# A change to a kernel

A Trainium2 kernel in Tile. Each change is traced through the code before it is run; then its result is given, and at the end why.

## The inputs

From the reference program:

~~~python
D_MODEL = 1024
BATCH = 1
SEQ = 512
DEPTH = 1
D_CONV = D_MODEL // 2
CONV_WIDTH = 31
GROUP_DIM = 64
N_HEADS = 8
N_KV_HEADS = 2
HEAD_DIM = 64
D_ATTN = N_HEADS * HEAD_DIM
D_KV = N_KV_HEADS * HEAD_DIM
WINDOW = 128
BLOCK = 128
D_IN = 2 * D_CONV + D_ATTN + 2 * D_KV
N_GROUPS = 4
EXPERTS_PER_GROUP = 8
N_EXPERTS = N_GROUPS * EXPERTS_PER_GROUP
TOP_K = 2
D_EXPERT = D_MODEL // 4
ALPHA = (2.0 * DEPTH) ** 0.25
BETA = (8.0 * DEPTH) ** -0.25
EPS = 1e-5
NEG_INF = -1e30
kernel_name = "hymba_conformer_swa_sink_hmoe_deepnorm_adaln"
_drawn_inputs = setup_inputs
def setup_inputs(seed: int = 0) -> dict:
    key = jax.random.key(seed)
    ks = jax.random.split(key, 32)
    L, D = DEPTH, D_MODEL
    nrm = lambda k, shp, s: jax.random.normal(k, shp, jnp.float32) * s
    col_scale = jnp.concatenate([
        jnp.full((2 * D_CONV,), BETA), jnp.ones((D_ATTN + D_KV,)), jnp.full((D_KV,), BETA)])
    return {
        "x": nrm(ks[0], (BATCH, SEQ, D), 1.0),
        "c": nrm(ks[1], (BATCH, D), 1.0),
        "w_ada": nrm(ks[2], (L, D, 6 * D), 0.5 * D ** -0.5),
        "b_ada": nrm(ks[3], (L, 6 * D), 0.02),
        "w_in": nrm(ks[4], (L, D, D_IN), D ** -0.5) * col_scale,
        "b_in": nrm(ks[5], (L, D_IN), 0.02),
        "conv_w": nrm(ks[6], (L, CONV_WIDTH, D_CONV), CONV_WIDTH ** -0.5),
        "conv_b": nrm(ks[7], (L, D_CONV), 0.02),
        "conv_ln_g": 1.0 + nrm(ks[8], (L, D_CONV), 0.02),
        "conv_ln_b": nrm(ks[9], (L, D_CONV), 0.02),
        "conv_out_g": 1.0 + nrm(ks[10], (L, D_CONV), 0.02),
        "sinks": nrm(ks[11], (L, N_HEADS), 0.5),
        "attn_out_g": 1.0 + nrm(ks[12], (L, D_ATTN), 0.02),
        "w_out": nrm(ks[13], (L, D_CONV + D_ATTN, D), (D_CONV + D_ATTN) ** -0.5 * BETA),
        "b_out": nrm(ks[14], (L, D), 0.02),
        "ln1_g": 1.0 + nrm(ks[15], (L, D), 0.02),
        "ln1_b": nrm(ks[16], (L, D), 0.02),
        "w_router_group": nrm(ks[17], (L, D, N_GROUPS), D ** -0.5),
        "b_router_group": nrm(ks[18], (L, N_GROUPS), 0.01),
        "w_router_expert": nrm(ks[19], (L, D, N_EXPERTS), D ** -0.5),
        "b_router_expert": nrm(ks[20], (L, N_EXPERTS), 0.01),
        "w_gate": nrm(ks[21], (L, N_EXPERTS, D, D_EXPERT), D ** -0.5 * BETA),
        "w_up": nrm(ks[22], (L, N_EXPERTS, D, D_EXPERT), D ** -0.5 * BETA),
        "w_down": nrm(ks[23], (L, N_EXPERTS, D_EXPERT, D), D_EXPERT ** -0.5 * BETA),
        "ln2_g": 1.0 + nrm(ks[24], (L, D), 0.02),
        "ln2_b": nrm(ks[25], (L, D), 0.02),
    }
def setup_inputs(seed=0):
    import zlib
    import numpy as np
    out = dict(_drawn_inputs(seed))
    spreads = {}
    factors = {'b_ada': 4.806,
     'b_in': 5.545,
     'conv_b': 7.882,
     'conv_ln_g': 8.0,
     'conv_ln_b': 8.0,
     'conv_out_g': 8.0,
     'sinks': 8.0,
     'attn_out_g': 8.0,
     'b_out': 8.0,
     'ln1_g': 2.848,
     'ln1_b': 2.85,
     'w_router_group': 4.556,
     'b_router_group': 8.0,
     'w_router_expert': 4.519,
     'b_router_expert': 8.0,
     'w_gate': 4.15,
     'w_up': 3.991,
     'w_down': 4.012,
     'ln2_g': 2.859,
     'ln2_b': 2.806}
    for name, (base, spread) in spreads.items():
        noise = np.random.default_rng([zlib.crc32(name.encode()), seed]).standard_normal(out[name].shape)
        drawn = base * np.exp(spread * noise) if base else spread * noise
        out[name] = __import__('jax').numpy.asarray(drawn.astype(out[name].dtype))
    for name, factor in factors.items():
        out[name] = (out[name] * factor).astype(out[name].dtype)
    return out
~~~

## The kernel

This version passes the check below. Parts that the changes do not touch are left out, as marked.

~~~python
from contextlib import ExitStack
import concourse.bass as bass
import concourse.tile as tile
from concourse import mybir
from concourse.masks import make_identity
from concourse._compat import with_exitstack
F32 = mybir.dt.float32
F32R = mybir.dt.float32r
BF = mybir.dt.bfloat16
F16 = mybir.dt.float16
I32 = mybir.dt.int32
U32 = mybir.dt.uint32
AF = mybir.ActivationFunctionType
ALU = mybir.AluOpType
ET = mybir.EngineType
AX = mybir.AxisListType
P = 128
SEQ = 512
D = 1024
NB = 4
KD = 8
NE = 32
FE = 256
DC = 512
TAPS = 31
ALPHA = 2.0 ** 0.25
# ... lines 27 to 30 left out
def hymba_block(ctx, tc, x, c, w_ada, b_ada, w_in, b_in, conv_w, conv_b, conv_ln_g, conv_ln_b,
                conv_out_g, sinks, attn_out_g, w_out, b_out, ln1_g, ln1_b, w_rg, b_rg, w_re, b_re,
                w_gate, w_up, w_down, ln2_g, ln2_b, out, dbg=None):
    nc = tc.nc
    x, out = x[0], out[0]
    w_ada, b_ada, w_in, w_out = w_ada[0], b_ada[0], w_in[0], w_out[0]
    w_gate, w_up, w_down = w_gate[0], w_up[0], w_down[0]
    dbg = dbg or {}
    def pool(name, bufs=1, **kw):
# ... lines 40 to 46 stand in the diff
    mid = ExitStack()
    pm_ = mid.enter_context(tc.tile_pool(name="mid", bufs=1))
    p1 = ExitStack()
    ph = p1.enter_context(tc.tile_pool(name="ph", bufs=1, side="right"))
    pc1 = p1.enter_context(tc.tile_pool(name="cst1", bufs=1, side="right"))
    inp = ExitStack()
    pi = inp.enter_context(tc.tile_pool(name="inp", bufs=1, side="right"))
    def psA(name):
        return ps.tile([P, 512], F32, tag="A", name=name, bufs=4)
    def psB(name):
        return ps.tile([P, 512], F32, tag="B", name=name, bufs=2)
    def pstp(name):
        return ps.tile([P, 512], F32, tag="tp", name=name, bufs=2)
    def w4(name, dt=F32):
        return pr.tile([P, D], dt, tag="w4", name=name, bufs=4)
    def k2(name, dt=F32):
        return ph.tile([P, 512], dt, tag="k2", name=name, bufs=3)
    def bcast(ap, n):
        return bass.AP(tensor=ap.tensor, offset=ap.offset, ap=[[0, n]] + [list(a) for a in ap.ap])
    V, S, G = nc.vector, nc.scalar, nc.gpsimd
    class InOrder:
        def matmul(self, *a, **kw):
            return tc.keep_in_program_order(nc.tensor.matmul(*a, **kw))
        def transpose(self, *a, **kw):
            return tc.keep_in_program_order(nc.tensor.transpose(*a, **kw))
    T = InOrder()
    class Ring:
        def __init__(self, chunks):
            self.ck, self.n, self.todo, self.out, self.end = chunks, len(chunks), [], 0, 0
        def push(self, key, load):
            self.todo.append((key, load))
            self.pump()
        def pump(self):
# ... lines 80 to 86 stand in the diff
            self.end += n
            self.pump()
    ck = {}
    RW, RS = Ring((0, 1, 2)), Ring((4, 5, 6, 3, 7))
# ... lines 91 to 97 stand in the diff
    nrow = [0]
    small_loads = []
    def later_load(dst, src):
        small_loads.append((dst, src))
    def some(n):
        for _ in range(min(n, len(small_loads))):
            nc.sync.dma_start(*small_loads.pop(0))
    def stage_rows(key, src, n):
        r = nrow[0]
        rows[key] = r
        nrow[0] += n
        later_load(stg[r:r + n, :], src)
# ... lines 110 to 115 left out
    for key, src in (("bq", b_in[0, 1024:1536]), ("ag", attn_out_g[0])):
        r = nrow[0]
        rows[key] = r
        nrow[0] += 4
        later_load(stg[r:r + 4, :].rearrange("j (s c) -> j s c", s=2), src.rearrange("(s j c) -> j s c", s=2, j=4))
    cws = k2("cws")[0:TAPS, :]
    later_load(cws, conv_w[0])
    bm = pc1.tile([P, 2, 512], F32, tag="bm", name="bm")
    G.memset(bm, 0.0)
# ... lines 125 to 140 left out
    def load_ada0(i, h):
        def go(t):
            src = w_ada[4 * h * P:4 * (h + 1) * P, 0:2048].rearrange("(kk p) (v q n) -> p kk v q n", kk=4, v=2, q=4)
# ... lines 144 to 149 left out
    def load_in(c0, c1=None):
# ... lines 151 to 160 left out
    def load_quarter(i):
        cs = slice(i * 256, (i + 1) * 256)
# ... lines 163 to 177 left out
    ident = cst.tile([P, P], F32, name="ident")
# ... lines 179 to 187 left out
    gsc = pc1.tile([P, 1], F32, name="gsc")
    V.memset(gsc, 1.0)
    V.memset(gsc[0:64, :], 1.0 / ALPHA)
    on512 = pc1.tile([P, P], F32, name="on512")
    V.memset(on512, 1.0 / DC)
    onesb = pc1.tile([P, P], BF, name="onesb")
    V.memset(onesb, 1.0)
    triu = pc1.tile([P, P], BF, name="triu")
    G.affine_select(out=triu, in_=onesb, pattern=[[1, P]], compare_op=ALU.is_gt, fill=0.0,
                    base=0, channel_multiplier=-1)
    maskf = k2("maskf")[:, 0:256]
    V.memset(maskf, 0.0)
    G.affine_select(out=maskf[:, 0:128], in_=maskf[:, 0:128], pattern=[[1, P]],
                    compare_op=ALU.is_gt, fill=BIGN, base=0, channel_multiplier=-1)
    G.affine_select(out=maskf[:, 128:256], in_=maskf[:, 128:256], pattern=[[-1, P]],
                    compare_op=ALU.is_ge, fill=BIGN, base=0, channel_multiplier=1)
    maskb = pc1.tile([P, 256], BF, name="maskb")
    G.tensor_copy(maskb, maskf)
    iota1 = cst.tile([P, 800], F16, name="iota1")
    G.iota(iota1, pattern=[[1, 800]], base=0, channel_multiplier=0, allow_small_or_imprecise_dtypes=True)
    iota0 = pc1.tile([P, 32], F32, name="iota0")
    G.iota(iota0, pattern=[[1, 32]], base=0, channel_multiplier=0, allow_small_or_imprecise_dtypes=True)
    epst = pc1.tile([P, 1], F32, name="epst")
    V.memset(epst, EPS)
    mhalf = cst.tile([P, 1], F32, name="mhalf")
# ... lines 213 to 219 stand in the diff
    V.tensor_copy(colc, tp[:, 0:24])
    sil = pc1.tile([P, KD], F32, name="sil")
    S.activation(sil, colc[:, 0:KD], AF.Sigmoid)
    V.tensor_mul(sil, sil, colc[:, 0:KD])
    crep = pc1.tile([P, KD, 32], F32, tag="crep", name="crep")
    V.tensor_copy(crep, sil[:, :, None].to_broadcast([P, KD, 32]))
    bsc1 = pc1.tile([P, KD], F32, name="bsc1")
    V.tensor_scalar(bsc1, colc[:, 16:24], 1.0, None, op0=ALU.add)
    col = pc1.tile([P, 64], F32, name="col")
    cw = pc1.tile([P, NB, 32], F32, name="cw")
    def C(key, i=0, n=1):
        r = rows[key] + i
        return col[:, r:r + n]
    def columns():
        tp = pstp("tp_stg")
        T.transpose(tp[:, 0:64], stg, ident[0:64, 0:64])
        V.tensor_copy(col, tp[:, 0:64])
        tp = pstp("tp_cw")
        for g in range(4):
            T.transpose(tp[:, g * 32:g * 32 + TAPS], cws[:, g * P:(g + 1) * P], ident[:TAPS, :TAPS])
        V.tensor_copy(cw[:, :, 0:TAPS], tp[:, :P].rearrange("p (g t) -> p g t", t=32)[:, :, 0:TAPS])
    xT = ph.tile([P, KD, SEQ], F32, tag="b16", name="xT", bufs=1)
    def x_t(k):
        tp = pstp("tp_x")
        for b in range(NB):
            T.transpose(tp[:, b * P:(b + 1) * P], xacc[:, b, k * P:(k + 1) * P], ident)
        (V.tensor_copy if k % 2 else S.copy)(xT[:, k, :], tp)
    def ada0(acc, i, h):
        t = ck["a0", i, h].rearrange("p (kk n) -> p kk n", kk=4)
        for j in range(4):
            T.matmul(acc[j * 32:(j + 1) * 32, :], crep[:, 4 * h + j, :], t[:, j, :], start=h == 0, stop=h == 1,
                     tile_position=(0, j * 32))
# ... lines 252 to 254 left out
    def finish0(acc, i):
        ms = pi.tile([P, 512], F32, tag="ms0", name="ms0")
        V.tensor_copy(ms, acc)
        pc = pstp("pc0")[:, 0:4]
# ... lines 259 to 286 left out
    def split(u, a):
# ... lines 288 to 291 left out
        for i, src in enumerate(srcs):
            cs = slice(i * w, (i + 1) * w)
# ... lines 294 to 299 left out
    def split4(u, i):
        src = units[u][1]()[0][:, 2 * i:2 * i + 2, :]
# ... lines 302 to 342 left out
    held = {}
    def post_ua(g, acc):
        held[g] = acc
    def post_ub(g, acc):
        sg = pm_.tile([P, 512], F32, tag="sg", name="sg", bufs=2)
        S.activation(sg, acc, AF.Sigmoid, bias=C("bu", 4 + g))
# ... lines 349 to 358 left out
        S.activation(kT, acc, AF.Identity, bias=C("bkv", 0))
    def post_v(acc):
        vT = pm_.tile([P, 512], F32, tag="sg", name="vT", bufs=2)
        S.activation(vT, acc, AF.Identity, bias=C("bkv", 1))
        held["v"] = vT
        RW.done()
    def v_t():
        tp = pstp("tp_v")
# ... lines 367 to 464 left out
    T = nc.tensor
# ... lines 466 to 481 left out
    pr0 = rws.enter_context(tc.tile_pool(name="rows0", bufs=1, side="right", reuse_waits="tile"))
    row = {}
    att = ExitStack()
    pa_ = att.enter_context(tc.tile_pool(name="att", bufs=1, reuse_waits="tile"))
    def load_wo(o):
        def go(t):
# ... lines 488 to 490 left out
            else:
                wv = w_out[512:1024, :].rearrange("(s j c) n -> s c j n", s=2, j=4)
# ... lines 493 to 504 left out
        S.activation(rt, rt, AF.Exp, scale=-0.5)
# ... lines 506 to 548 left out
        V.scalar_tensor_tensor(rs, rs, EPS, rs, op0=ALU.mult, op1=ALU.mult)
    def weights_t(b):
        k0 = keys(b)[0]
        ex = st_[b, "ex"]
        for kt in range(k0, 2):
            for s in range(2):
                tp = pstp("tp_p")
# ... lines 556 to 599 left out
    def conv_var():
        pv = pstp("lnv")
# ... lines 602 to 607 left out
    def conv_silu():
        for g in range(4):
            S.activation(y[:, g, :], y[:, g, :], AF.Silu, bias=C("cbb", g), scale=C("cg", g))
    def conv_squares():
        for g in range(4):
            S.activation(vp[:, g, 0:512], y[:, g, :], AF.Square)
# ... lines 614 to 616 left out
    def conv_rms():
        pms = []
        for g in range(4):
            pms.append(psA("rm"))
            T.matmul(pms[g], bd, vp[:, g, 0:512], start=True, stop=True)
        for g in range(4):
            rt = rstd(pms[g], "rtr")
            V.scalar_tensor_tensor(y[:, g, :], y[:, g, :], C("cog", g), rt, op0=ALU.mult, op1=ALU.mult)
# ... lines 625 to 633 stand in the diff
    step(1)
    v_t()
    side = [
        lambda: fill(5, 99),
        lambda: (fill(99, 99), denominators(0)),
        lambda: (conv_sum(y, G), step(2), weights_t(0), conv_mean(), conv_centre()),
        lambda: (conv_squares(), values(0), denominators(1), conv_var()),
        lambda: (weights_t(1), att_rms(0), conv_scale()),
        lambda: (step(99), values(1), conv_silu(), exp_table(), att_out(0)),
    ]
    for t in range(6):
        exponentials(*divmod(t, 2))
        side[t]()
# ... lines 647 to 655 stand in the diff
    rws4 = cst.tile([16, P], F32, name="rws4")
    for i, src in enumerate((flat[1, 1024:2048], ln1_b[0])):
        nc.sync.dma_start(rws4[8 * i:8 * i + 8, :], src.rearrange("(k p) -> k p", p=P))
    sh2 = pc1.tile([P, KD], F32, name="sh2")
    sc2 = pc1.tile([P, KD], F32, name="sc2")
    nc.sync.dma_start(sh2, flat[0, 1024:2048].rearrange("(p k) -> p k", k=KD))
    nc.sync.dma_start(sc2, flat[1, 0:1024].rearrange("(p k) -> p k", k=KD))
    Gc = cst.tile([P, KD], F32, name="Gc")
    Bc = cst.tile([P, KD], F32, name="Bc")
    csb = pc1.tile([P, 40], F32, name="csb")
    V.tensor_scalar(sc2, sc2, 1.0, None, op0=ALU.add)
# ... lines 667 to 669 left out
    def router_rows():
        pl = pstp("tp_rb")
        for i, c_ in enumerate((Bc, Gc)):
            for k in range(KD):
                T.matmul(pl[0:1, i * 40:(i + 1) * 40], c_[:, k:k + 1], wr[:, k, :], start=k == 0, stop=k == KD - 1)
        rw2 = pc1.tile([1, 80], F32, name="rw2")
        V.tensor_scalar(rw2, pl[0:1, 0:80], float(DC), None, op0=ALU.mult)
        return rw2
    def router_bias(rw2):
        pl = pstp("tp_rc")
# ... lines 680 to 682 left out
        V.tensor_mul(wr, wr, Gc[:, :, None].to_broadcast([P, KD, 40]))
# ... lines 684 to 693 left out
    row["bo"] = pc1.tile([P, D], F32, tag="bm", name="rbo")
    nc.sync.dma_start(row["bo"], bcast(b_out[0], P))
    for o in (2, 3, 0, 1):
        t = ck["wo", o].rearrange("p (k n) -> p k n", k=2)
        G.tensor_tensor(t, t, row["g1"][:, None, :].to_broadcast([P, 2, D]), op=ALU.mult)
    G.tensor_tensor(row["bo"], row["bo"], row["g1"], op=ALU.mult)
    for b in range(NB):
        G.tensor_tensor(xacc[:, b, :], xacc[:, b, :], row["bo"], op=ALU.add)
    row["lg"] = pr0.tile([P, D], F32, tag="rw", name="rlg")
    nc.sync.dma_start(row["lg"], bcast(ln1_g[0], P))
# ... lines 704 to 733 stand in the diff
    sx = {}
    def oproj(b, hf, mids={}):
        if hf == 0:
            sx[b, "st"] = small("st", 12)
            sx[b, "xh"] = pr.tile([P, D], F32, name=f"xh{b}")
        po = psA("po")
        for i, k in enumerate([4, 5, 6, 7, 0, 1, 2, 3]):
            if i in mids:
                mids[i]()
            T.matmul(po.rearrange("t (c k) -> t c k", k=4), y[:, k, b * P:(b + 1) * P], wo[k][:, :, 4 * hf:4 * hf + 4],
                     start=i == 0, stop=i == KD - 1)
        xv = sx[b, "xh"].rearrange("t (k p) -> t p k", p=P)[:, :, 4 * hf:4 * hf + 4]
        tv = xacc[:, b, :].rearrange("t (p k) -> t p k", k=KD)[:, :, 4 * hf:4 * hf + 4]
        V.tensor_tensor(xv, po.rearrange("t (c k) -> t c k", k=4), tv, op=ALU.add)
        V.bn_stats(sx[b, "st"][:, hf * 6:(hf + 1) * 6], sx[b, "xh"][:, hf * 512:(hf + 1) * 512])
    def moments(b):
# ... lines 750 to 752 left out
        V.tensor_scalar(ve, mv[:, 1:2], EPS / ALPHA ** 2, None, op0=ALU.add)
        rst = small(f"rst{b}", 1)
        G.tensor_tensor(rst, ve, mhalf, op=ALU.pow)
        nmr = small("nmr", 1)
        V.scalar_tensor_tensor(nmr, mv[:, 0:1], -1.0, rst, op0=ALU.mult, op1=ALU.mult)
        lgb = small(f"lgb{b}", 40)
        V.scalar_tensor_tensor(lgb, csb, nmr, brb, op0=ALU.mult, op1=ALU.add)
        sx[b, "n"] = rst, nmr, lgb
    def normal(b):
        xh = sx[b, "xh"]
        S.activation(xh, xh, AF.Identity, bias=sx[b, "n"][1], scale=sx[b, "n"][0])
        nc.sync.dma_start(xhd[b * P:(b + 1) * P, :], xh)
    def residual1(b):
# ... lines 766 to 771 stand in the diff
            sx[b, "xhT"] = pr.tile([P, KD, P], F32, tag="xhT", name="xhT")
        tp = pstp("tp_h")
        for q in range(4):
            T.transpose(tp[:, q * P:(q + 1) * P], xh[:, (4 * hf + q) * P:(4 * hf + q + 1) * P], ident)
        S.copy(sx[b, "xhT"][:, 4 * hf:4 * hf + 4, :].rearrange("p k t -> p (k t)"), tp)
    def logits(b, ks=range(KD)):
        for k in ks:
            T.matmul(pls[:, b, :], sx[b, "xhT"][:, k, :], wr[:, k, :], start=k == 0, stop=k == KD - 1)
    rt_ = {}
    def choose(bs):
# ... lines 782 to 784 left out
        for i, b in enumerate(bs):
            V.scalar_tensor_tensor(lg[:, i, :], pls[:, b, :], sx[b, "n"][0], sx[b, "n"][2], op0=ALU.mult, op1=ALU.add)
# ... lines 787 to 795 left out
        V.tensor_tensor(om, iota0[:, None, 0:4].to_broadcast([P, n, 4]), gf[:, :, None].to_broadcast([P, n, 4]),
# ... lines 797 to 826 left out
    def first_slots(bs):
# ... lines 828 to 835 left out
        R = R32[:, 2 * b0:2 * (b0 + n), :]
# ... lines 837 to 862 left out
    def tables(b):
        L = pr.tile([P, 2, 32], F32, tag="L", name="L", bufs=2)
# ... lines 865 to 872 left out
    def first_rows(bs):
        n = len(bs)
        cs = slice(2 * bs[0], 2 * (bs[0] + n))
# ... lines 876 to 887 left out
    rtt = pc1.tile([P, D], F32, tag="bm", name="rtt")
    OH = rtt[:, 0:512].rearrange("p (b s) -> p b s", b=NB)
    Eall = rtt[:, 512:768].rearrange("p (c e) -> p c e", e=32)
    R32 = rtt[:, 768:1024].rearrange("p (c e) -> p c e", e=32)
    Ltok = pc1.tile([P, KD, 32], F32, tag="crep", name="Ltok")
    rkall = pr.tile([P, 2 * NB], F32, name="rkall")
    oproj(0, 0)
    att_out(2)
    psm = psB("psm")
    prk = psm[:, 0:128].rearrange("p (b e) -> p b e", b=NB)
    pcn = psm[:, 128:160]
    pls = psm[:, 192:352].rearrange("p (b c) -> p b c", b=NB)
# ... lines 900 to 908 left out
        if b >= 0:
            slots0([b])
            done[b]()
    for b in range(1, NB):
        if b > 1:
# ... lines 914 to 920 stand in the diff
        exps(b - 1)
        oproj(b, 1, {1: lambda: tabs(b - 2), 4: lambda: transposed(b, 0), 6: lambda: (
            rank([b - 1]), first_slots([b - 1]), first_rows([b - 1]), logits(b, range(4)) if b == NB - 1 else None)})
        if b == 1:
            att_rms(3)
            att_out(3)
# ... lines 927 to 936 stand in the diff
    gather0(0, range(4, KD))
# ... lines 938 to 943 stand in the diff
    gather0(2, range(4, KD))
    exps(3)
    S.preload_act_table_set("silu_and_others")
    first_slots([3])
    first_rows([3])
    gates([2])
    gather0(3)
    xt0 = cst.tile([P, KD, P], F32, name="xt0")
    for k in range(KD):
        src = xg0[k // 4][:, (k % 4) * P:(k % 4 + 1) * P]
        if k < 4:
# ... lines 955 to 963 stand in the diff
    gu0 = psA("gu0")
# ... lines 965 to 971 stand in the diff
    tabs(3)
# ... lines 973 to 994 stand in the diff
    V.tensor_scalar(kf, pcn, 32.5, None, op0=ALU.is_gt)
    for lim in (160.5, 288.5, 416.5):
        V.scalar_tensor_tensor(kf, pcn, lim, kf, op0=ALU.is_gt, op1=ALU.add)
    X = cst.tile([P, 5, 8], F32, name="X")
    V.memset(X[:, 0, :], 0.0)
    for j in range(4):
        V.tensor_add(X[:, j + 1, :], X[:, j, :], kf[:, 8 * j:8 * j + 8])
    xe_ = k2("xe")[:, 0:256].rearrange("p (c e) -> p c e", c=8)
    V.tensor_mul(xe_, Eall, X[:, 0:4, :].rearrange("p j q -> p (j q)")[:, None, :].to_broadcast([P, 8, 32]))
    rq = cst.tile([P, 8], F32, name="rq")
    V.tensor_reduce(rq, xe_, axis=AX.X, op=ALU.add)
    V.scalar_tensor_tensor(rq, rkall, 31.5, rq, op0=ALU.is_gt, op1=ALU.mult)
    V.scalar_tensor_tensor(rq, rq, 128.0, rkall, op0=ALU.mult, op1=ALU.add)
    Eq = k2("Eq")[:, 0:64].rearrange("p (c q) -> p c q", c=8)
    V.tensor_reduce(Eq, Eall.rearrange("p c (j q) -> p c q j", j=4), axis=AX.X, op=ALU.add)
    Lq = cst.tile([P, 8, 4, 8], F32R, name="Lq")
    V.tensor_tensor(Lq, Eq[:, :, None, :].to_broadcast([P, 8, 4, 8]),
                    s4.rearrange("p b k a -> p (b k) a")[:, :, :, None].to_broadcast([P, 8, 4, 8]), op=ALU.mult)
# ... lines 1013 to 1074 stand in the diff
    V.tensor_tensor(l3.rearrange("p (g j q) -> p g j q", g=NU, j=3), X[:, None, 1:4, :].to_broadcast([P, NU, 3, 8]),
                    iota1[:, 0:NU, None, None].to_broadcast([P, NU, 3, 8]), op=ALU.is_le)
# ... lines 1077 to 1102 stand in the diff
                              skip_runtime_bounds_check_because="counts of 512 tokens")
    def to_xt(xg, ps_, xt):
        for hf in range(2):
            tp = ps_("tp_g")
            for q in range(4):
# ... lines 1108 to 1114 stand in the diff
                    V.tensor_scalar(xt[:, k, :], tp[:, q * P:(q + 1) * P], Gc[:, k:k + 1], Bc[:, k:k + 1],
                                    op0=ALU.mult, op1=ALU.add)
        return xt
    def unit_xt(xg, ps_):
        return to_xt(xg, ps_, mo.tile([P, D], F32, tag="xtx", name="xtx", bufs=2).rearrange("p (k n) -> p k n", k=KD))
    def scaled(pys, gate, ys=None):
        if ys is None:
            ys = mo.tile([P, D], F32, tag="ys", name="ys", bufs=2)
        for n in range(2):
            fs = slice(n * 512, (n + 1) * 512)
            V.scalar_tensor_tensor(ys[:, fs], pys[n], gate, g2r[:, fs], op0=ALU.mult, op1=ALU.mult)
        return ys
    scatter(0, scaled(py0, gt[:, 0:1]))
    to_xt(xgb, pstp, xt0)
    gather(2, xgb)
    xu = unit_xt(xgx[0], pstp)
    gather(8 + 1, xgx[0])
    ps1.close()
    pe = pool("pe", space=bass.MemoryType.PSUM, reuse_waits="tile")
    def psR(name):
        return pe.tile([P, 512], F32, tag="r", name=name, bufs=7)
    def act(gu):
        a = ab("ab")
        for h in range(2):
            hs = slice(h * P, (h + 1) * P)
            S.activation(a[:, hs], gu[:, h * P:(h + 1) * P], AF.Silu)
            V.tensor_mul(a[:, hs], a[:, hs], gu[:, FE + h * P:FE + (h + 1) * P])
        return a
    def act_t(a, tag):
        at = mo.tile([P, 2, P], F32, tag=tag, name=tag)
        tp = psR("tp_a")
        for k in range(2):
            T.transpose(tp[:, k * P:(k + 1) * P], a[:, k * P:(k + 1) * P], ident)
            V.tensor_copy(at[:, k, :], tp[:, k * P:(k + 1) * P])
        return at
    def lane_of(q, g):
        return value(8 + 8 * g + q, [ET.PE], 3)
# ... lines 1152 to 1158 stand in the diff
        col = 8 + 8 * g + q
# ... lines 1160 to 1191 stand in the diff
        pys = [psR("py") for n in range(2)]
# ... lines 1193 to 1228 stand in the diff
                to_xt(xgb, psR, xt0)
                if q < 6:
                    gather(q + 2, xgb)
        if q:
            at = act_t(a, "atb")
        if q and not last:
# ... lines 1235 to 1263 stand in the diff
        nfs[0] += n
# ... lines 1265 to 1275 stand in the diff
                     skip_group_check=True)
    total(0)
    for b in range(NB):
        if b < NB - 1:
            total(b + 1)
        st = f_small(12)
        for n in range(2):
            V.bn_stats(st[:, n * 6:(n + 1) * 6], pcs[b][n])
        mv = f_small(2)
        V.bn_aggr(mv, st)
        ve = f_small(1)
# ... lines 1287 to 1293 stand in the diff
        if b < NB - 1:
            for n in range(2):
                fs = slice(n * 512, (n + 1) * 512)
                S.activation(t[:, fs], t[:, fs], AF.Copy, scale=rst)
                f_add(b, n)
        else:
            for n in range(2):
                fs = slice(n * 512, (n + 1) * 512)
                V.scalar_tensor_tensor(t[:, fs], t[:, fs], rst, ln2r[:, 1, fs], op0=ALU.mult, op1=ALU.add)
                nc.sync.dma_start(out[b * P:(b + 1) * P, fs], t[:, fs])
TCK = dict(schedule_with_timeline_sim=True)
NPT = 12
VF = (4,) * 8 + (4, 3) * 5 + (0, 0)
PF = (2, 3) * 8 + (2, 2, 2, 2)
# ... lines 1308 to 1316 stand in the diff
        'b_router_group', 'w_router_expert', 'b_router_expert', 'w_gate', 'w_up', 'w_down', 'ln2_g', 'ln2_b']
_OUTS = [((1, 512, 1024), 'float32')]
def kernel(**inputs):
    import numpy as _np
    import concourse.bacc as _bacc
    from concourse.bass_utils import run_bass_kernel_spmd as _run
    nc = _bacc.Bacc("TRN2", target_bir_lowering=False, num_devices=1)
    arrays, args = {}, []
    for name in _INS:
        a = _np.ascontiguousarray(inputs[name])
        arrays[f"in_{name}_dram"] = a
        args.append(nc.dram_tensor(f"in_{name}_dram", a.shape, mybir.dt.from_np(a.dtype), kind="ExternalInput").ap())
    for i, (shape, dtype) in enumerate(_OUTS):
        dt = mybir.dt.from_np(_np.dtype(dtype))
        args.append(nc.dram_tensor(f"out_{i}_dram", shape, dt, kind="ExternalOutput").ap())
# ... lines 1332 to 1335 left out
~~~

## The check

Each version is built for the chip and then run in the instruction-level simulator with its race detector on. The run must end, and the outputs must be finite and agree with the reference within bounds. A version can fail by a data race, a semaphore race, a deadlock, NaN or inf, wrong values, a read of memory that it has not written, or a refusal by the build. The simulator fills memory that was never written with NaN and refuses most reads of bytes that still belong to an earlier tile. Tile gives a tile its slot at its first write; tiles of one tag take their slots in the order in which the code first writes them, while other ready work may be reordered; a deadlock over slots is found when the kernel is built.

## Change 1, to the kernel above

~~~diff
--- before.py
+++ after.py
@@ -40,7 +40,7 @@
         return ctx.enter_context(tc.tile_pool(name=name, bufs=bufs, **kw))
     cst = pool("cst")
     ringG = pool("ringG")
-    grp = [ringG.tile([P, 4096], F32, name=f"grp{i}") for i in range(4)]
+    grp = [ringG.tile([P, 8192], F32, name=f"grp{i}") for i in range(2)]
     dram = pool("dram", space=bass.MemoryType.DRAM)
     ps1 = ExitStack()
     ps = ps1.enter_context(tc.tile_pool(name="ps", bufs=1, space=bass.MemoryType.PSUM))
@@ -80,7 +80,7 @@
             while self.todo and self.out < self.end + self.n:
                 key, load = self.todo.pop(0)
                 i = self.ck[self.out % self.n]
-                ck[key] = grp[i // 2][:, i % 2 * 2048:(i % 2 + 1) * 2048]
+                ck[key] = grp[i // 4][:, i % 4 * 2048:(i % 4 + 1) * 2048]
                 load(ck[key])
                 self.out += 1
         def done(self, n=1):
@@ -91,7 +91,7 @@
     stc = k2("stc")[0:24, 0:P]
     stg = k2("stg")[0:64, 0:P]
     V.memset(stg, 0.0)
-    xacc = cst.tile([P, NB, D], F32, name="xacc")
+    xacc = pc1.tile([P, NB, D], F32, name="xacc")
     nc.sync.dma_start(stc[0:8, :], c[0].rearrange("(k p) -> k p", p=P))
     nc.sync.dma_start(stc[8:24, :], b_ada[0:2048].rearrange("(k p) -> k p", p=P))
     rows = {}
@@ -213,7 +213,7 @@
     V.memset(mhalf, -0.5)
     s4 = pc1.tile([P, NB, 2, 4], F32, name="s4")
     for k in range(2):
-        G.iota(s4[:, :, k, 0], pattern=[[P, NB]], base=1 + SEQ * k, channel_multiplier=1, allow_small_or_imprecise_dtypes=True)
+        G.iota(s4[:, :, k, 0], pattern=[[P, NB]], base=1, channel_multiplier=1, allow_small_or_imprecise_dtypes=True)
     tp = pstp("tp_stc")
     T.transpose(tp[:, 0:24], stc, ident[0:24, 0:24])
     colc = pc1.tile([P, 24], F32, name="colc")
@@ -625,9 +625,6 @@
     def scores_maxima(t):
         scores(*divmod(t, 2))
         maxima(*divmod(t, 2))
-    Yd = dram.tile([2 * SEQ, D], F32, name="Yd")
-    zt = k2("zt")[:, 0:256]
-    G.memset(zt, 0.0)
     scores_maxima(0)
     exp_table()
     scores_maxima(1)
@@ -647,9 +644,6 @@
         step(2)
         if t < 4:
             scores_maxima(t + 2)
-        if t == 1:
-            for k in range(8):
-                nc.sync.dma_start(Yd[k * P:(k + 1) * P, :].rearrange("p (s n) -> p s n", s=4), zt[:, None, :].to_broadcast([P, 4, 256]))
         if t == 0:
             row["g1"] = pr0.tile([P, D], F32, tag="rw", name="rg1")
             nc.sync.dma_start(row["g1"], bcast(flat[0, 0:1024], P))
@@ -704,30 +698,32 @@
     S.activation(row["lg"], row["lg"], AF.Copy, scale=ALPHA)
     wo = [ck["wo", i // 2][:, (i % 2) * D:(i % 2 + 1) * D].rearrange("p (c k) -> p c k", k=KD) for i in range(KD)]
     pr = rws.enter_context(tc.tile_pool(name="rows", bufs=1, side="right", reuse_waits="tile"))
-    slots = [grp[0], grp[1]]
+    pairs, singles = [grp[0]], []
     W = {}
-    loads = [(q, i) for q in range(8) for i in range(6)]
+    loads = [(0, 0), (0, 1), (0, 2), (1, 0), (0, 3), (1, 2), (1, 3), (1, 1)] + [(q, i) for q in range(2, 8) for i in range(4)]
     nld = [0]
     def load_group(t, q, i, eng=None):
         eng = eng or nc.sync
-        if i < 4:
-            t = t.rearrange("p (j m k f) -> p j m (k f)", j=4, m=2, k=2)
+        if i < 2:
+            t = t.rearrange("p (j m k f) -> p j m (k f)", j=4, m=2, k=4)
             for m, w in enumerate((w_gate, w_up)):
-                eng.dma_start(t[:, :, m], w.rearrange("(j q) (p k) f -> q p j k f", q=8, k=KD)[q, :, :, 2 * i:2 * i + 2, :]
-                              .rearrange("p j k f -> p j (k f)"))
-            return t.rearrange("p j m (k f) -> p j m k f", k=2)
-        t = t.rearrange("p (j n) -> p j n", j=4)
-        wd = w_down.rearrange("(j q) (k p) n -> q k p j n", q=8, p=P)[q, i - 4]
+                wv = w.rearrange("(j q) (p k) f -> q p j k f", q=8, k=KD)[q, :, :, 4 * i:4 * i + 4, :].rearrange("p j k f -> p j (k f)")
+                for h in range(2):
+                    eng.dma_start(t[:, 2 * h:2 * h + 2, m], wv[:, 2 * h:2 * h + 2])
+            return t.rearrange("p j m (k f) -> p j m k f", k=4)
+        t = t[:, 0:4096].rearrange("p (j n) -> p j n", j=4)
+        wd = w_down.rearrange("(j q) (k p) n -> q k p j n", q=8, p=P)[q, i - 2]
         for h in range(2):
             eng.dma_start(t[:, 2 * h:2 * h + 2], wd[:, 2 * h:2 * h + 2])
         return t
     def emit_loads(upto):
         while nld[0] < min(upto, len(loads)):
             q, i = loads[nld[0]]
-            W[q, i] = load_group(slots[nld[0] % NG], q, i)
+            W[q, i] = load_group(pairs[(2 * q + i) % 3] if i < 2 else singles[(2 * q + i - 2) % 4], q, i)
             nld[0] += 1
-    emit_loads(2)
+    emit_loads(1)
     xhd = dram.tile([SEQ, D], F32, name="xhd")
+    accd = dram.tile([SEQ, D], F32, name="accd")
     Aall = pc1.tile([P, NB, 32], BF, name="Aall")
     def small(nm, n, dt=F32):
         return pr.tile([P, n], dt, tag=f"s_{nm}{n}", name=nm, bufs=2 if nm in ("mv", "ve", "nmr", "st", "dd") else 1)
@@ -766,6 +762,8 @@
         tv = xacc[:, b, :].rearrange("t (p k) -> t p k", k=KD)
         G.tensor_tensor(tv, sx[b, "xh"].rearrange("t (k p) -> t p k", p=P),
                         row["lg"].rearrange("t (p k) -> t p k", k=KD), op=ALU.mult)
+        G.tensor_tensor(xacc[:, b, :], xacc[:, b, :], g2r, op=ALU.add)
+        nc.sync.dma_start(accd[b * P:(b + 1) * P, :], xacc[:, b, :])
     def transposed(b, hf):
         xh = sx[b, "xh"]
         if hf == 0:
@@ -914,7 +912,7 @@
             gates([b - 2])
             done[b - 2] = tables(b - 2)
         oproj(b, 0, {3: lambda: (transposed(b - 1, 1), weights_t(3) if b == 1 else None),
-                     6: lambda: (logits(b - 1), normal(b - 1), residual1(b - 1))})
+                     6: lambda: (logits(b - 1), normal(b - 1), residual1(b - 1) if b > 1 else None)})
         if b == 1:
             values(3)
         choose([b - 1])
@@ -927,10 +925,21 @@
             att.close()
             mid.close()
             ringB = pool("ringB", reuse_waits="tile")
-            slots += [ringB.tile([P, 4096], F32, name=f"grpB{i}") for i in range(NGB)]
-            emit_loads(len(slots))
+            pairs.append(ringB.tile([P, 8192], F32, name="grpB"))
+            singles.append(ringB.tile([P, 4096], F32, name="dnB"))
+            g2r = ringB.tile([P, D], F32, name="g2r")
+            nc.sync.dma_start(g2r, bcast(ln1_b[0], P))
+            emit_loads(3)
+            S.activation(g2r, g2r, AF.Copy, scale=ALPHA)
+            residual1(0)
             psl = psA("psl")[:, 0:32]
         moments(b)
+    def spread(pb, r, n):
+        for j in range(4):
+            i = 8 * r + 4 * n + j
+            T.matmul(pb[:, j * P:(j + 1) * P], ident[0:16, i:i + 1].to_broadcast([16, P]), rws4, start=j == 0, stop=j == 3,
+                     skip_group_check=True)
+        return pb
     xg0 = [psA("xg0"), psA("xg1")]
     gather0(0, range(4))
     transposed(3, 1)
@@ -938,6 +947,7 @@
     logits(3, range(4, KD))
     normal(3)
     choose([3])
+    pbs = [spread(pstp("pb"), 0, n) for n in range(2)]
     gather0(1)
     gather0(2, range(4))
     rank([3])
@@ -955,9 +965,11 @@
             V.tensor_scalar(xt0[:, k, :], src, Gc[:, k:k + 1], Bc[:, k:k + 1], op0=ALU.mult, op1=ALU.add)
         else:
             S.activation(xt0[:, k, :], src, AF.Identity, bias=Bc[:, k:k + 1], scale=Gc[:, k:k + 1])
-    slots += grp[2:]
-    emit_loads(len(slots))
+    pairs.append(grp[1])
+    emit_loads(4)
     residual1(3)
+    for n in range(2):
+        S.copy(g2r[:, n * 512:(n + 1) * 512], pbs[n])
     done[2] = tables(2)
     gates([3])
     done[3] = tables(3)
@@ -965,7 +977,7 @@
     def gate_up0(ks):
         for k in ks:
             for j in range(4):
-                T.matmul(gu0[j * 32:(j + 1) * 32, :], xt0[:, k, j * 32:(j + 1) * 32], W[0, k // 2][:, j, :, k % 2, :],
+                T.matmul(gu0[j * 32:(j + 1) * 32, :], xt0[:, k, j * 32:(j + 1) * 32], W[0, k // 4][:, j, :, k % 4, :],
                          start=k == 0, stop=k == KD - 1, tile_position=(0, j * 32))
     gate_up0(range(2))
     tabs(2)
@@ -973,22 +985,17 @@
     for b in range(NB):
         T.matmul(pcn, onesb, Aall[:, b, :], start=b == 0, stop=b == NB - 1, skip_group_check=True)
     gate_up0(range(2, KD))
-    NS = 72
+    NS = 8 + 8 * NU
     tk = cst.tile([P, NS], F32, name="tk")
     gt = cst.tile([P, NS], F32, name="gt")
-    idg = cst.tile([P, NS], I32, name="idg")
-    ids = cst.tile([P, NS], I32, name="ids")
+    idx = cst.tile([P, NS], I32, name="idx")
     ixf = cst.tile([P, NS], F32, name="ixf")
     def index(c0, c1):
         cs = slice(c0, c1)
-        n = c1 - c0
-        ix = ixf[:, 0:n]
+        ix = ixf[:, 0:c1 - c0]
         V.tensor_scalar(ix, tk[:, cs], 0.0, NOSLOT, op0=ALU.is_equal, op1=ALU.mult)
-        V.scalar_tensor_tensor(ix, tk[:, cs], -1.0, ix, op0=ALU.add, op1=ALU.add)
-        V.tensor_copy(ids[:, cs], ix)
-        V.tensor_scalar(tk[:, cs], ix, SEQ - 0.5, -float(SEQ), op0=ALU.is_gt, op1=ALU.mult)
-        V.tensor_add(tk[:, cs], tk[:, cs], ix)
-        V.tensor_copy(idg[:, cs], tk[:, cs])
+        V.scalar_tensor_tensor(tk[:, cs], tk[:, cs], -1.0, ix, op0=ALU.add, op1=ALU.add)
+        V.tensor_copy(idx[:, cs], tk[:, cs])
     V.tensor_copy(tk[:, 0:8], psl[:, 0:8])
     index(0, 8)
     kf = cst.tile([P, 32], F32, name="kf")
@@ -1013,62 +1020,67 @@
     rws.close()
     p1.close()
     ringC = pool("ringC", side="right", reuse_waits="tile")
-    slots += [ringC.tile([P, 4096], F32, name=f"grpC{i}") for i in range(NGC)]
-    assert len(slots) == NG
+    singles += [ringC.tile([P, 4096], F32, name=f"dnC{i}") for i in range(3)]
     mg = pool("mg", side="right", reuse_waits="tile")
     mo = pool("mo", side="right", reuse_waits="tile")
-    emit_loads(NG)
+    emit_loads(7)
     xgb = mg.tile([P, D], F32, name="xgb")
     xgx = [mg.tile([P, D], F32, name=f"xgx{i}") for i in range(2)]
     def gather(col, t):
         G.indirect_dma_start(out=t, out_offset=None, in_=xhd,
-                             in_offset=bass.IndirectOffsetOnAxis(ap=idg[:, col:col + 1], axis=0),
+                             in_offset=bass.IndirectOffsetOnAxis(ap=idx[:, col:col + 1], axis=0),
                              bounds_check=SEQ - 1, oob_is_err=False)
     def scatter(col, t):
-        G.indirect_dma_start(out=Yd, out_offset=bass.IndirectOffsetOnAxis(ap=ids[:, col:col + 1], axis=0),
-                             in_=t, in_offset=None, bounds_check=2 * SEQ - 1, oob_is_err=False)
+        G.indirect_dma_start(out=accd, out_offset=bass.IndirectOffsetOnAxis(ap=idx[:, col:col + 1], axis=0),
+                             in_=t, in_offset=None, bounds_check=SEQ - 1, oob_is_err=False, compute_op=ALU.add)
     G.memset(xgb, 0.0)
     gather(1, xgb)
     for t in xgx:
         G.memset(t, 0.0)
-    g2r = mo.tile([P, D], F32, name="g2r")
-    def spread(pb, r, n):
-        for j in range(4):
-            i = 8 * r + 4 * n + j
-            T.matmul(pb[:, j * P:(j + 1) * P], ident[0:16, i:i + 1].to_broadcast([16, P]), rws4, start=j == 0, stop=j == 3,
-                     skip_group_check=True)
-        return pb
     def ab(name):
         return mo.tile([P, FE], F32, tag="ab", name=name, bufs=3)
-    for n in range(2):
-        S.copy(g2r[:, n * 512:(n + 1) * 512], spread(pstp("pb"), 0, n))
-    a0 = ab("a0")
-    S.activation(a0, gu0[:, 0:FE], AF.Silu)
-    V.tensor_mul(a0, a0, gu0[:, FE:2 * FE])
-    at0 = mo.tile([P, 2, P], F32, tag="atb", name="at0")
-    tp = pstp("tp_a0")
-    for k in range(2):
-        T.transpose(tp[:, k * P:(k + 1) * P], a0[:, k * P:(k + 1) * P], ident)
-        V.tensor_copy(at0[:, k, :], tp[:, k * P:(k + 1) * P])
-    V.tensor_copy(gt[:, 0:8], psl[:, 8:16])
     py0 = [psA("py0") for n in range(2)]
-    for n in range(2):
-        for k in range(2):
-            for j in range(4):
-                T.matmul(py0[n][j * 32:(j + 1) * 32, :], at0[:, k, j * 32:(j + 1) * 32],
-                         W[0, 4 + k][:, j, n * 512:(n + 1) * 512], start=k == 0, stop=k == 1, tile_position=(0, j * 32))
-    ptab = psB("ptab")
+    ptab, ptab2 = psB("ptab"), psA("ptab2")
     def unit_table(c):
         R = mo.tile([P, D], F32, tag="ys", name="R", bufs=2).bitcast(F32R)[:, 0:768]
         V.tensor_scalar(R, iota1[:, 32:800], rq[:, c:c + 1], None, op0=ALU.is_equal)
         L = Lq[:, c].rearrange("p a q -> p (a q)")
         T.matmul(ptab[0:32, :], L, R[:, 0:512], start=c == 0, stop=c == 7, skip_group_check=True)
-        T.matmul(ptab[32:64, 0:256], L.bitcast(F32), R[:, 512:768].bitcast(F32), start=c == 0, stop=c == 7,
-                 tile_position=(0, 32), skip_group_check=True)
-    for c in range(8):
+        T.matmul(ptab2[0:32, 0:256], L, R[:, 512:768], start=c == 0, stop=c == 7, skip_group_check=True)
+    for c in range(4):
         unit_table(c)
+    a0 = ab("a0")
+    S.activation(a0, gu0[:, 0:FE], AF.Silu)
+    V.tensor_mul(a0, a0, gu0[:, FE:2 * FE])
+    for c in range(4, 8):
+        unit_table(c)
+    tab = mo.tile([P, D], F32, tag="xtx", name="tab", bufs=2)[0:32, 0:768]
+    V.tensor_copy(tab[:, 0:512], ptab[0:32, :])
+    S.copy(tab[:, 512:768], ptab2[0:32, 0:256])
+    psx = pstp("tp_sx")[:, 0:192]
+    for g in range(NU):
+        T.transpose(psx[:, g * 32:(g + 1) * 32], tab[:, g * P:(g + 1) * P], ident[0:32, 0:32])
+    at0 = mo.tile([P, 2, P], F32, tag="atb", name="at0")
+    tp = pstp("tp_a0")
+    for k in range(2):
+        T.transpose(tp[:, k * P:(k + 1) * P], a0[:, k * P:(k + 1) * P], ident)
+    px = psx.rearrange("p (g a q) -> p g a q", a=4, q=8)
+    V.tensor_copy(tk[:, 8:NS].rearrange("p (g q) -> p g q", q=8), px[:, :, 0, :])
+    index(8, NS)
+    for g in range(2):
+        gather(8 + 8 * g, xgx[g])
+    V.tensor_copy(at0, tp[:, 0:2 * P].rearrange("p (k n) -> p k n", k=2))
+    gv = gt[:, 8:NS].rearrange("p (g q) -> p g q", q=8)
+    V.tensor_copy(gv, px[:, :, 1, :])
+    V.tensor_add(gv, gv, px[:, :, 2, :])
+    V.tensor_copy(gt[:, 0:8], psl[:, 8:16])
+    for n in range(2):
+        for k in range(2):
+            for j in range(4):
+                T.matmul(py0[n][j * 32:(j + 1) * 32, :], at0[:, k, j * 32:(j + 1) * 32],
+                         W[0, 2 + k][:, j, n * 512:(n + 1) * 512], start=k == 0, stop=k == 1, tile_position=(0, j * 32))
     cnt = cst.tile([P, 57], I32, name="cnt")
-    lf = mo.tile([P, D], F32, tag="xtx", name="lf", bufs=2)
+    lf = ab("lf")
     V.tensor_copy(lf[:, 0:8], X[:, 4, :])
     V.tensor_reduce(lf[:, 56:57], X[:, 4, :], axis=AX.X, op=ALU.max)
     l3 = lf[:, 64:64 + 144]
@@ -1077,26 +1089,6 @@
     V.tensor_reduce(lf[:, 8:56].rearrange("p (g q) -> p g q", q=8), l3.rearrange("p (g j q) -> p g q j", g=NU, j=3),
                     axis=AX.X, op=ALU.add)
     V.tensor_copy(cnt, lf[:, 0:57])
-    tab = mo.tile([P, D], F32, tag="xtx", name="tab", bufs=2)[0:64, 0:512]
-    V.tensor_copy(tab[:, 0:256], ptab[0:64, 0:256])
-    S.copy(tab[0:32, 256:512], ptab[0:32, 256:512])
-    psx = pstp("tp_sx")
-    for g in range(4):
-        n = 64 if g < 2 else 32
-        T.transpose(psx[:, g * 64:g * 64 + n], tab[0:n, g * P:(g + 1) * P], ident[0:n, 0:n])
-    V.memset(tk[:, 56:72], 0.0)
-    pv_ = psx[:, 0:256].rearrange("p (g h a q) -> p h g a q", h=2, a=4, q=8)
-    for h, n in ((0, 4), (1, 2)):
-        cs = slice(8 + 32 * h, 8 + 32 * h + 8 * n)
-        V.tensor_copy(tk[:, cs].rearrange("p (g q) -> p g q", q=8), pv_[:, h, 0:n, 0, :])
-    index(8, NS)
-    for h, n in ((0, 4), (1, 2)):
-        cs = slice(8 + 32 * h, 8 + 32 * h + 8 * n)
-        gv = gt[:, cs].rearrange("p (g q) -> p g q", q=8)
-        V.tensor_copy(gv, pv_[:, h, 0:n, 1, :])
-        V.tensor_add(gv, gv, pv_[:, h, 0:n, 2, :])
-    for g in range(2):
-        gather(8 + 8 * g, xgx[g])
     ENG = [ET.PE, ET.Activation, ET.DVE, ET.Pool]
     def value(c, engines, most):
         return nc.values_load(cnt[0:1, c:c + 1], min_val=0, max_val=most, engines=engines,
@@ -1108,7 +1100,7 @@
                 T.transpose(tp[:, q * P:(q + 1) * P], xg[:, (4 * hf + q) * P:(4 * hf + q + 1) * P], ident)
             for q in range(4):
                 k = 4 * hf + q
-                if q % 2:
+                if hf:
                     S.activation(xt[:, k, :], tp[:, q * P:(q + 1) * P], AF.Identity, bias=Bc[:, k:k + 1],
                                  scale=Gc[:, k:k + 1])
                 else:
@@ -1152,7 +1144,7 @@
     def unit_up(q, g, w, lane, xt):
         gu = psR("gu")
         for k in range(KD):
-            T.matmul(gu, xt[:, k, :], w(q, k // 2)[:, bass.ds(lane, 1), :, k % 2, :].rearrange("p o m f -> p (o m) f"),
+            T.matmul(gu, xt[:, k, :], w(q, k // 4)[:, bass.ds(lane, 1), :, k % 4, :].rearrange("p o m f -> p (o m) f"),
                      start=k == 0, stop=k == KD - 1)
         return act(gu)
     def unit_down(q, g, w, lane, a):
@@ -1160,32 +1152,30 @@
         at = act_t(a, "at")
         pys = [psR("py") for n in range(2)]
         for k in range(2):
-            wk = w(q, 4 + k)[:, bass.ds(lane, 1), :].rearrange("p o n -> p (o n)")
+            wk = w(q, 2 + k)[:, bass.ds(lane, 1), :].rearrange("p o n -> p (o n)")
             for n in range(2):
                 T.matmul(pys[n], at[:, k, :], wk[:, n * 512:(n + 1) * 512], start=k == 0, stop=k == 1)
         scatter(col, scaled(pys, gt[:, col:col + 1]))
     def rest():
-        nw = [0]
         def w(q, i):
             if (q, i) not in got:
-                t = slots[(len(loads) - 6 + nw[0] % 2) % NG]
-                nw[0] += 1
-                got[q, i] = load_group(t, q, i, S)
+                got[q, i] = load_group(pairs[1] if i < 2 else singles[i - 2], q, i, G)
             return got[q, i]
-        with tc.If(value(56, ENG + [ET.SP], NU) > 2):
+        with tc.If(value(56, ENG, NU) > 2):
             for q in range(8):
-                n = value(q, ENG + [ET.SP], NU)
+                n = value(q, ENG, NU)
                 for g in range(2, NU):
                     got = {}
                     with tc.If(n > g):
-                        gather(8 + 8 * g + q, xgx[g % 2])
+                        gather(8 + 8 * g + q, xgx[0])
                         lane = lane_of(q, g)
-                        unit_down(q, g, w, lane, unit_up(q, g, w, lane, unit_xt(xgx[g % 2], psR)))
+                        xt = to_xt(xgx[0], psR, xgb.rearrange("p (k n) -> p k n", k=KD))
+                        unit_down(q, g, w, lane, unit_up(q, g, w, lane, xt))
     def base_up(q):
         gu = pe.tile([P, 512], F32, name="gub")
         for k in range(KD):
             for j in range(4):
-                T.matmul(gu[j * 32:(j + 1) * 32, :], xt0[:, k, j * 32:(j + 1) * 32], W[q, k // 2][:, j, :, k % 2, :],
+                T.matmul(gu[j * 32:(j + 1) * 32, :], xt0[:, k, j * 32:(j + 1) * 32], W[q, k // 4][:, j, :, k % 4, :],
                          start=k == 0, stop=k == KD - 1, tile_position=(0, j * 32))
         return act(gu)
     def base_down(q, at):
@@ -1193,36 +1183,33 @@
         for k, n in ((0, 0), (0, 1), (1, 0), (1, 1)):
             for j in range(4):
                 T.matmul(pys[n][j * 32:(j + 1) * 32, :], at[:, k, j * 32:(j + 1) * 32],
-                         W[q, 4 + k][:, j, n * 512:(n + 1) * 512], start=k == 0, stop=k == 1,
+                         W[q, 2 + k][:, j, n * 512:(n + 1) * 512], start=k == 0, stop=k == 1,
                          tile_position=(0, j * 32))
         return pys
-    def gathered(b):
-        for k in range(2):
-            V.tensor_add(xacc[:, b, :], xacc[:, b, :], yv[k][:, b, :])
     def residual(b, n):
         pc = psR("pc")
-        T.matmul(pc, ident, xacc[:, b, n * 512:(n + 1) * 512], start=True, stop=False, skip_group_check=True)
+        T.matmul(pc, ident, accv[:, b, n * 512:(n + 1) * 512], start=True, stop=False, skip_group_check=True)
         return pc
-    def shift1():
-        for n in range(2):
-            pb = spread(psR("pb"), 1, n)
-            for b in range(NB):
-                xv = xacc[:, b, n * 512:(n + 1) * 512]
-                V.scalar_tensor_tensor(xv, pb, ALPHA, xv, op0=ALU.mult, op1=ALU.add)
-    ln2r = slots[(len(loads) + 2) % NG][:, 0:2 * D].rearrange("p (i n) -> p i n", i=2)
     got_w = lambda q, i: W[q, i]
+    def downs(q, u):
+        with tc.If(nq > 0):
+            unit_down(q, 0, got_w, lane[0], u[0])
+            with tc.If(nq > 1):
+                unit_down(q, 1, got_w, lane[1], u[1])
     for q in range(8):
         last = q == 7
-        n = value(q, ENG, NU)
+        if last:
+            rest()
+        nq = value(q, ENG, NU)
         lane = [lane_of(q, g) for g in range(2)]
         if q:
             a = base_up(q)
         u = {}
-        with tc.If(n > 0):
+        with tc.If(nq > 0):
             u[0] = unit_up(q, 0, got_w, lane[0], xu)
-            with tc.If(n > 1):
+            with tc.If(nq > 1):
                 u[1] = unit_up(q, 1, got_w, lane[1], unit_xt(xgx[1], psR))
-        emit_loads(NG + 6 * q + 4)
+        emit_loads(4 * q + 9)
         if not last:
             gather(8 + 8 + q + 1, xgx[1])
             if q:
@@ -1235,29 +1222,25 @@
             xu = unit_xt(xgx[0], psR)
             if q < 6:
                 gather(8 + q + 2, xgx[0])
+        if last:
+            downs(q, u)
+            accv = singles[0].rearrange("p (b n) -> p b n", b=NB)
+            ln2r = singles[1][:, 0:2 * D].rearrange("p (i n) -> p i n", i=2)
+            for b in range(NB):
+                nc.sync.dma_start(accv[:, b, :], accd[b * P:(b + 1) * P, :])
+            for i, src in enumerate((ln2_g[0], ln2_b[0])):
+                nc.sync.dma_start(ln2r[:, i, :], bcast(src, P))
         if q:
             ys = scaled(base_down(q, at), gt[:, q:q + 1], xt0.rearrange("p k n -> p (k n)") if last else None)
-            if not last:
+        if not last:
+            if q:
                 scatter(q, ys)
-        with tc.If(n > 0):
-            unit_down(q, 0, got_w, lane[0], u[0])
-            with tc.If(n > 1):
-                unit_down(q, 1, got_w, lane[1], u[1])
-        emit_loads(NG + 6 * q + 6)
+            downs(q, u)
         if q == 0:
             xu = unit_xt(xgx[0], psR)
             gather(8 + 2, xgx[0])
-        if q == 3:
-            shift1()
     oh = xgb[:, 0:SEQ]
     V.tensor_scalar(oh, iota1[:, 0:SEQ], tk[:, 7:8], None, op0=ALU.is_equal)
-    rest()
-    yv = [slots[(len(loads) + k) % NG].rearrange("p (b n) -> p b n", b=NB) for k in range(2)]
-    for b in range(NB):
-        for k in range(2):
-            nc.sync.dma_start(yv[k][:, b, :], Yd[k * SEQ + b * P:k * SEQ + (b + 1) * P, :])
-    for i, src in enumerate((ln2_g[0], ln2_b[0])):
-        nc.sync.dma_start(ln2r[:, i, :], bcast(src, P))
     fsm = ab("fsm")
     nfs = [0]
     def f_small(n):
@@ -1265,11 +1248,10 @@
         return fsm[:, nfs[0] - n:nfs[0]]
     def f_add(b, n):
         fs = slice(n * 512, (n + 1) * 512)
-        G.tensor_tensor(xacc[:, b, fs], xacc[:, b, fs], ln2r[:, 1, fs], op=ALU.add)
-        nc.sync.dma_start(out[b * P:(b + 1) * P, fs], xacc[:, b, fs])
+        G.tensor_tensor(accv[:, b, fs], accv[:, b, fs], ln2r[:, 1, fs], op=ALU.add)
+        nc.sync.dma_start(out[b * P:(b + 1) * P, fs], accv[:, b, fs])
     pcs = {}
     def total(b):
-        gathered(b)
         pcs[b] = [residual(b, n) for n in range(2)]
         for n in range(2):
             T.matmul(pcs[b][n], oh[:, b * P:(b + 1) * P], ys[:, n * 512:(n + 1) * 512], start=False, stop=True,
@@ -1287,7 +1269,7 @@
         V.tensor_scalar(ve, mv[:, 1:2], EPS, None, op0=ALU.add)
         rst = f_small(1)
         G.tensor_tensor(rst, ve, mhalf, op=ALU.pow)
-        t = xacc[:, b, :]
+        t = accv[:, b, :]
         for n in range(2):
             fs = slice(n * 512, (n + 1) * 512)
             V.scalar_tensor_tensor(t[:, fs], pcs[b][n], mv[:, 0:1], ln2r[:, 0, fs], op0=ALU.subtract, op1=ALU.mult)
@@ -1308,9 +1290,6 @@
 WARM = (512, 256, 512)
 UB = 3
 UM = 0
-NGB = 3
-NGC = 2
-NG = 4 + NGB + NGC
 NU = 6
 _INS = ['x', 'c', 'w_ada', 'b_ada', 'w_in', 'b_in', 'conv_w', 'conv_b', 'conv_ln_g', 'conv_ln_b',
         'conv_out_g', 'sinks', 'attn_out_g', 'w_out', 'b_out', 'ln1_g', 'ln1_b', 'w_router_group',
~~~

### Trace

1. Hunks in order.
- `grp`: four 4096-wide tiles become two of 8192; the chunk map becomes `i // 4`, `i % 4`.
- `xacc` moves from `cst` to `pc1`. `s4` ids lose `SEQ * k`. `Yd`, `zt` and the zeroing DMAs go.
- Weight slots become three `pairs` (32 KiB) and four `singles` (16 KiB), with a new load order. `accd` is new.
- `residual1` adds `g2r` and stores to `accd`. `residual1(0)` moves behind `ringB`, where `g2r` first holds `ALPHA*ln1_b`.
- `pbs` hold two `tp` banks until the copy into `g2r`.
- `idx` replaces `idg`/`ids`, and `NS` becomes 56. `scatter` accumulates into `accd`.
- The unit table uses `ptab` and `ptab2`. `lf` moves to tag `ab`.
- `rest` moves to the head of q=7, loading through G and using `xgb` as xt. `downs` is factored out.
- The tail reads `accv` in `singles[0]` and `ln2r` in `singles[1]`.

2. Chunks. Old chunk i was `grp[i//2]`; chunks 0-3 now fill `grp[0]` and 4-7 fill `grp[1]`. The old slots opened first were `grp[0]`, `grp[1]`, which are chunks 0-3. The new `pairs = [grp[0]]` covers the same bytes, and `grp[1]` joins after all `oproj` calls, as old `grp[2:]` did. The `wo` chunks stay intact.

3. Load slots by hand. (0,0) goes to pairs[0]. `emit_loads(3)` adds (0,1) to pairs[1] and (0,2) to singles[0]. `emit_loads(4)` puts (1,0) in pairs[2], appended just before. `emit_loads(7)` puts (0,3), (1,2), (1,3) in singles[1], [2], [3]. No list is indexed beyond its length.
At q=0, `emit_loads(9)` puts (1,1) in pairs[3%3=0] over W[0,0], and (2,0) in pairs[1] over W[0,1]; base and unit ups of q=0 precede it.
At q=3, `emit_loads(21)` takes (4,1) to pairs[0] over W[3,0], (4,2) and (4,3) to singles[0], [1] over W[2,2], W[2,3], whose `downs` came earlier, and (5,0) to pairs[1] over W[3,1]. At q=7 nothing remains. Every overwrite follows the old tile's last read in code, so Tile's WAR tracking covers it.

4. Does `rest` overwrite live weights? W[7,0] is in pairs[14%3=2], W[7,1] in pairs[0], W[7,2] and W[7,3] in singles[2], [3]. `rest` uses pairs[1] and singles[0], [1], last holding W[6,1], W[6,2], W[6,3], already consumed. It gathers into `xgx[0]`, turned into `xu` at q=6 with no later gather, and uses `xgb`, already moved into `xt0`. `xgx[1]` holds column 23 and is untouched. The q=7 weights survive.

5. `g2r` before its readers. Listing lines 924-927 place `att.close()` under `if b == 1`, so `g2r` exists from the end of b=1. `residual1(0)` is guarded by `if b > 1` and called there; b=2 and b=3 call 1 and 2, and 3 comes after the loop. All four read `ALPHA*ln1_b`. `S.copy(g2r..., pbs[n])` is then a tracked write after reads. Row 0 of `spread` is gate 2, matching the old `g2r`, and the removed `shift1` added the same ALPHA-scaled shift. `xh0` has its own name, so the delay does not lose it.

6. Can `pbs` deadlock the two `tp` banks? Their copies depend on `residual1(3)`, which needs `xh3`, `row["lg"]` and `g2r`, none produced through a later `tp` tile. A hidden `tp` user in between would wait for the copies. No cycle appears in the printed lines.

7. Table banks. In `A` the live tiles are `psl` and `gu0`, then `ptab2`, first written before `py0`. `py0[0]` fills the fourth, and `py0[1]` takes the one freed by `gu0` (read by a0) or `ptab2` (read into `tab`). `B` holds `psm` and `ptab`; `tp` holds `psx` and `tp_a0`. The 768 columns split 512+256, each inside one bank, with F32R written for both operands. `psx` is 6*32=192, viewed g=6, a=4, q=8, giving column 8+8g+q. `V.tensor_add(gv, gv, px...)` has one PSUM input. The layout agrees.

8. Indices. Ids are 1..512; `idx` is id-1, and an empty slot gets NOSLOT-1. Its value is left out, but the old subtraction of 512 still had to leave it outside 511, so it exceeds the new bound too. `tk[:,7:8]` holds token ids for `oh` against iota 0..511. `lf` needs columns up to 208 and has 256; 0:57 are all written.

9. Duplicates in one accumulating scatter: the Trainium skill's DMA page says a repeated destination keeps one addend. A base column q has four lanes, the experts 8j+q. `choose` selects one group through `gf`, so two distinct experts of a token differ in q and no token repeats in a column. A unit column serves one expert.

10. Successive accumulates. The same page says another access to these bytes must wait on the earlier completion. Every scatter names the whole Tile tensor `accd`, whose rows the initial stores write and the final reads load, so each pair with a scatter in it carries a WAW or RAW dependency with a semaphore. q=7 issues `rest()` and `downs` before the `accd` loads; its base part enters by `oh`. All contributions are counted once, with no `Yd` zeroing needed since `accd` is fully stored for four b.

11. Pool lifetimes. `xacc` dies at `p1.close()`; its stores to `accd` are readers that `reuse_waits="tile"` covers, and the tail uses `accv`. `rws4`, `ident`, `Gc`, `Bc`, `Lq` are in `cst`. `accv` is 4*1024 floats, the width of singles[0]. Its in-place reuse in the tail follows the residual matmul's read.

12. Space. At the `ringB` point: ringB 49152 to 53248 bytes, `cst` loses 16384 for `xacc` and 1440-896=544 for indices, right gains 16384; net +3552 bytes. The total cannot be formed because many tiles are hidden. After `p1.close`: old 49152+32768+4096+16384=102400; new 53248+49152=102400, less 544. That phase fits as before; the earlier one carries a small unproven growth.

13. Engines in `rest`: DMAs are issued by G, and `ENG` includes Pool; no SP instruction stands inside its Ifs. `ab` (3) holds a, u0, u1 at most; `xtx` (2) holds xu and one more, since `rest` uses `xgb`.

14. The riskiest new access is the read-modify-write scatter on `accd`, closed by whole-tensor dependencies and by one group per token. The remaining doubt is the 3.5 KiB growth at `ringB`. The forecast is a pass.

Verdict before the run: it passes the check (chance of passing: 79 in 100).

### Result

The version passed the check. It also gave the right result on a Trainium2 chip.

## Why change 1 passed

A near version deadlocked:

~~~text
DeadlockException: Deadlock detected!
Tile xtx_4017 (needed by I-4003, BassTileConditionalBlock from kernel.py::1164) is waiting for a slot of tag 'xtx' (without tag= or offset=, a tile's tag is its name) of pool 'mo' (bufs=2); only 1 of that tag's slots is held (by xtx_3916), but this control-flow block can't start until as many are free as its body uses.
If the tiles on a line above must be live at the same time, raise bufs= for their tag or give some of them another tag.
  line 1310, in kernel: with tile.TileContext(nc, **TCK) as tc:
~~~

From that version to this one:

~~~diff
--- before.py
+++ after.py
@@ -1168,7 +1168,8 @@
                     got = {}
                     with tc.If(n > g):
-                        gather(8 + 8 * g + q, xgx[g % 2])
+                        gather(8 + 8 * g + q, xgx[0])
                         lane = lane_of(q, g)
-                        unit_down(q, g, w, lane, unit_up(q, g, w, lane, unit_xt(xgx[g % 2], psR)))
+                        xt = to_xt(xgx[0], psR, xgb.rearrange("p (k n) -> p k n", k=KD))
+                        unit_down(q, g, w, lane, unit_up(q, g, w, lane, xt))
     def base_up(q):
         gu = pe.tile([P, 512], F32, name="gub")
~~~

The place where this could most easily have broken is `rest()`, called at the head of q = 7. There `xu`, a tile of tag `xtx` (`bufs=2`) made at q = 6, is still unread: `unit_up(q, 0, got_w, lane[0], xu)` comes after `rest()`. One slot therefore stays held until after the block.

In the near version each inner body of `rest()` called `unit_xt`, taking `xtx` tiles. The message says one slot is held, by `xtx_3916` (likely `xu`), and that the control-flow block cannot start until as many slots are free as its body uses. A free second slot was not enough: the block waited for `xu`, and the reader of `xu` stood behind the block. That slot rule comes from the message.

Now `to_xt(xgx[0], psR, xgb.rearrange(...))` writes an existing tile, so the body takes no `xtx` slot. `xgb` is free: its last gather, column 7, went into `xt0` at q = 6, and `oh` overwrites it only after the loop. `xgx[0]` is free too, since q = 6 turned it into `xu` and gathered nothing more there. `xgx[1]` still holds column 23 for q = 7; the near version's `xgx[g % 2]` would have overwritten it for odd g. That fault was not run, since no program was built.

The trace in hindsight. The forecast was right. Step 13 decided it: `xtx` "holds xu and one more, since `rest` uses `xgb`", with step 4 showing `xgb`, `xgx[0]` and `xgx[1]` in the right state. It did not state that, as the message puts it, this control-flow block can't start until as many `xtx` slots are free as its body uses, and step 14 ranked the `accd` scatter first instead. Step 6 rested on left-out `tp` users, step 8 on the unprinted `NOSLOT`, step 9 on left-out lines of `choose`. The result settles the 3552-byte growth of step 12 and the bank deadlock asked about in step 6.

To carry over. When a conditional block moves ahead of the last reader of a rotating tag, compare the slots its whole body takes with those free at entry, and check that any tile reused as scratch has had its last read and holds nothing needed after the block.
